# A change to a kernel

A Trainium2 kernel in raw Bass. Each change is traced through the code before it is run; then its result is given, and at the end why.

## The inputs

From the reference program:

~~~python
D_MODEL = 1024
BATCH = 1
SEQ = 512
DEPTH = 2
N_MIXERS = 4
HEAD_DIM = 64
N_HEADS = D_MODEL // HEAD_DIM
SWA_KV_HEADS = 4
SWA_WINDOW = 128
SWA_BLOCK = 128
NSA_KV_GROUPS = 2
NSA_CMP_LEN = 32
NSA_CMP_STRIDE = 16
NSA_SEL_LEN = 64
NSA_TOPK = 8
NSA_WINDOW = 512
NSA_QBLOCK = 64
NSA_FORCE_BONUS = 1.0e4
GLA_HEADS = 4
GLA_DK = D_MODEL // 2
GLA_DV = D_MODEL
GLA_GATE_RANK = 16
GLA_TAU = 16.0
GLA_CHUNK = 64
POOL_WINDOWS = (2, 4, 8, 16)
POOL_GROUP = D_MODEL // 4
MEM_LEN = 256
XATTN_HEADS = 4
FFN_DIM = 2816
DN_ALPHA = (2 * DEPTH) ** 0.25
DN_BETA = (8 * DEPTH) ** -0.25
LN_EPS = 1e-5
NEG_INF = -1e30
SWA_IN = N_HEADS * HEAD_DIM + 2 * SWA_KV_HEADS * HEAD_DIM
NSA_IN = N_HEADS * HEAD_DIM + 6 * NSA_KV_GROUPS * HEAD_DIM + 3 * N_HEADS
GLA_IN = 2 * GLA_DK + 2 * GLA_DV + GLA_GATE_RANK
kernel_name = 'hybrid_interleaved_deepnorm_macaron_block'
~~~

The reference program's inputs, by name, type and shape:

~~~text
x: float32 [1, 512, 1024]
mem: float32 [1, 256, 1024]
ln_g: float32 [2, 4, 1024]
ln_b: float32 [2, 4, 1024]
ffn1_w_gate: float32 [2, 1024, 2816]
ffn1_w_up: float32 [2, 1024, 2816]
ffn1_w_down: float32 [2, 2816, 1024]
ffn2_w_gate: float32 [2, 1024, 2816]
ffn2_w_up: float32 [2, 1024, 2816]
ffn2_w_down: float32 [2, 2816, 1024]
xattn_w_q: float32 [2, 1024, 1024]
xattn_w_kv: float32 [2, 1024, 2048]
xattn_w_o: float32 [2, 1024, 1024]
swa_w_in: float32 [1, 1024, 1536]
swa_sinks: float32 [1, 16]
swa_w_out: float32 [1, 1024, 1024]
nsa_w_in: float32 [1, 1024, 1840]
nsa_cmp_pos: float32 [1, 2, 32, 64]
nsa_cmp_w1: float32 [1, 2, 32, 64, 64]
nsa_cmp_w2: float32 [1, 2, 64, 64]
nsa_w_out: float32 [1, 1024, 1024]
gla_w_in: float32 [0, 1024, 3088]
gla_w_gate2: float32 [0, 16, 512]
gla_b_gate: float32 [0, 512]
gla_norm_g: float32 [0, 256]
gla_w_out: float32 [0, 1024, 1024]
pool_w: float32 [0, 4, 256, 256]
pool_scale: float32 [0, 1024]
~~~

## The kernel

This version passes the check below. Parts that the changes do not touch are left out, as marked.

~~~python
from contextlib import ExitStack
import numpy as np
import concourse.bass as bass
from concourse import mybir
ALU = mybir.AluOpType
ACT = mybir.ActivationFunctionType
AX = mybir.AxisListType
F32 = mybir.dt.float32
F32R = mybir.dt.float32r
I32 = mybir.dt.int32
P = 128
D = 1024
KC = D // P
SEQ = 512
NT = SEQ // P
MEM = 256
MT = MEM // P
DEPTH = 2
HEADS = 16
FFN = 2816
FPARTS = (8, 7, 7)
NCMP = SEQ // 16 - 1
CL = 32
EPS = 1e-5
ALPHA = (2 * DEPTH) ** 0.25
MASKED = -1.0e34
SLOTS = 4
SLAB = KC * P
NLN = 4 * DEPTH
assert sum(FPARTS) * P == FFN
class Stage:
    def __init__(self, kind, s0, n, x=None, part=None, nf=None, h0=None, w=None, ln=None, first=None, last=None,
                 of=None):
        self.kind, self.s0, self.n, self.x, self.part, self.nf, self.h0 = kind, s0, n, x, part, nf, h0
        self.w, self.ln, self.first, self.last, self.of = w, ln, first, last, of
        self.id = self.sem = None
class Unit:
    def __init__(self, u, b, half, head, br, i, keys, g, first, last):
        self.u, self.b, self.half, self.head, self.br = u, b, half, head, br
        self.i, self.keys, self.g, self.first, self.last = i, keys, g, first, last
class Group:
    def __init__(self, g, br, b, half, head, first):
        self.g, self.br, self.b, self.half, self.head, self.first = g, br, b, half, head, first
        self.last = first
class Block:
    def __init__(self, b, first):
        self.b, self.first, self.last, self.groups = b, first, first, 0
class Turn:
    def __init__(self, kind):
        self.kind, self.units, self.groups, self.blocks = kind, [], [], []
        self.heads = self.n = self.ng = self.nb = 0
def head_pairs(kind):
    if kind == "swa":
        return [(i, i + 4) if e == 0 else (8 + i, 12 + i) for i in range(4) for e in range(2)]
    return [(c, c + 8) for c in range(8)]
def plan():
    stages, chunks = [], []
    def stage(kind, sizes, **more):
        stages.append(Stage(kind, len(chunks), len(sizes), **more))
        chunks.extend(sizes)
    ln = 0
    def ffn(layer, which, ln):
        for part, nf in enumerate(FPARTS):
            h0 = sum(FPARTS[:part])
            stage("up", [KC] * (2 * nf), x=ln, part=part, nf=nf, h0=h0, w=(layer, which))
            stage("out", [nf] * KC, part=part, nf=nf, h0=h0, ln=ln, w=(layer, which),
                  first=part == 0, last=part == len(FPARTS) - 1, of="ffn")
# ... lines 68 to 82 left out
def attention_units(kind):
    T = Turn(kind)
# ... lines 85 to 106 left out
        block.last = len(T.units) - 1
        block.groups = len(T.groups)
        T.blocks.append(block)
    T.heads = nblocks if kind == "x" else 2 * nblocks
    T.n, T.ng, T.nb = len(T.units), len(T.groups), nblocks
    return T
def build(nc, io):
    stages, chunks = plan()
    total = len(chunks)
    with ExitStack() as ctx:
        def sb(name, shape, dt=F32):
            return ctx.enter_context(nc.sbuf_tensor(name, shape, dt))
        def sem(name):
            return ctx.enter_context(nc.semaphore(name))
        x = sb("x", [P, KC, SEQ])
        x_hi = sb("x_hi", [P, KC, SEQ], F32R)
        x_lo = sb("x_lo", [P, KC, SEQ], F32R)
        h_hi = sb("h_hi", [P, 12, SEQ], F32R)
        h_lo = sb("h_lo", [P, 12, SEQ], F32R)
        w_raw = [sb(f"w_raw{i}", [P, SLAB]) for i in range(SLOTS)]
        w_hi = [sb(f"w_hi{i}", [P, SLAB], F32R) for i in range(SLOTS)]
        w_lo = [sb(f"w_lo{i}", [P, SLAB], F32R) for i in range(SLOTS)]
        mem_hi = h_hi[:, 8:12, :].rearrange("p a b -> p (a b)").rearrange("p (k m) -> p k m", k=KC)
        mem_lo = h_lo[:, 8:12, :].rearrange("p a b -> p (a b)").rearrange("p (k m) -> p k m", k=KC)
        kvs = sb("kvs", [P, 4096])
        keysT = kvs[:, 0:2048].rearrange("p (n t) -> p n t", n=4)
        vals = kvs[:, 2048:3072].rearrange("p (n i d) -> p n i d", n=2, i=NT)
        kcmpT = kvs[:, 3072:3072 + NCMP]
        vcmp = kvs[0:NCMP, 3136:3136 + P]
        memkT = kvs[:, 0:2048].rearrange("p (c m) -> p c m", c=KC)
        memv = kvs[:, 2048:4096].rearrange("p (i d) -> p i d", i=MT)
        mem_raw = kvs[:, 0:2048].rearrange("p (k m) -> p k m", k=KC)
        wk = sb("wk", [P, 8704])
        gated = [wk[:, 512 * i:512 * (i + 1)] for i in range(2)]
        hidden = [wk[:, 1024 + 512 * i:1024 + 512 * (i + 1)] for i in range(2)]
        ysum = wk[:, 2048:2560]
        std = wk[:, 2560:3072]
        rstd = wk[:, 3072:3584]
        square = [wk[:, 3584 + 512 * i:3584 + 512 * (i + 1)] for i in range(4)]
        biasb = [wk[:, 640 * i:640 * (i + 1)] for i in range(2)]
        sS = [wk[:, 1280 + 512 * i:1280 + 512 * (i + 1)] for i in range(2)]
        prob = [wk[:, 2304 + 512 * i:2304 + 512 * (i + 1)] for i in range(2)]
        probT = [wk[:, 3328 + 512 * i:3328 + 512 * (i + 1)] for i in range(2)]
        qs = [wk[:, 4352 + 1024 * i:4352 + 1024 * (i + 1)].rearrange("p (c t) -> p c t", c=2) for i in range(2)]
        otok = [wk[:, 6400 + 1024 * i:6400 + 1024 * (i + 1)] for i in range(2)]
        otmp = wk[:, 8448:8704]
        cw1 = wk[:, 0:4096].rearrange("p (n l e) -> p n l e", n=2, l=CL)
        cblk = [wk[:, 4096 + 992 * i:4096 + 992 * (i + 1)].rearrange("p (l n) -> p l n", l=CL) for i in range(2)]
        cpos = wk[:, 6144:6208].rearrange("p (n l) -> p n l", n=2)
        cw2 = wk[:, 6208:6336].rearrange("p (n e) -> p n e", n=2)
        ch1 = [wk[:, 6336 + 32 * i:6336 + 32 * i + NCMP] for i in range(2)]
        lng = sb("lng", [P, NLN, KC])
        lnb = sb("lnb", [P, NLN, KC])
        ones = sb("ones", [P, P])
        ident = sb("ident", [P, P])
        slope_swa = sb("slope_swa", [P, HEADS])
        slope_nsa = sb("slope_nsa", [P, HEADS])
        sinks = sb("sinks", [P, HEADS])
        dist_i = sb("dist_i", [P, 896], I32)
        dist = sb("dist", [P, 896])
        eps = sb("eps", [P, 1])
        gates = sb("gates", [P, NT, 48])
        small = sb("small", [P, 96])
        negm = small[:, 0:16]
        sums = small[:, 16:32]
        sinkexp = small[:, 32:48]
        tot = small[:, 48:52]
        rinv = small[:, 52:56]
        rgate = small[:, 56:60]
        rowmax = small[:, 60:76]
        cmpmax = small[:, 76:80]
        bank = [ctx.enter_context(nc.psum_tensor(f"bank{i}", [P, 512], F32)) for i in range(8)]
        B_OT, B_PV, B_S, B_T, B_MU, B_VAR = 1, 2, 4, 6, 4, 5
        raw_landed = [sem(f"raw_landed{i}") for i in range(SLOTS)]
        hi_ready = sem("hi_ready")
        lo_ready = sem("lo_ready")
        slab_done = sem("slab_done")
        x_ready = [sem(f"x_ready{n}") for n in range(NLN)]
        x_in = sem("x_in")
        cleared = sem("cleared")
        x_hi0 = sem("x_hi0")
        consts_in = sem("consts_in")
        pool_set = sem("pool_set")
        iota_done = sem("iota_done")
# ... lines 191 to 194 left out
        out_done = sem("out_done")
        ln = {k: sem("ln_" + k) for k in ("sum", "mu", "dev", "sq", "var", "std", "rstd", "norm", "xf")}
        for n, st in enumerate(stages):
            st.id = n
# ... lines 199 to 221 left out
        def prior(st, kind=None):
            return next(s for s in reversed(stages[:st.id]) if kind is None or s.kind == kind)
        block = ctx.enter_context(nc.Block())
        def raw_count(base, i):
            return 16 * (base // SLOTS + 1) + 16 * i
        @block.sync
        def _(sp):
            def load(base, i, src):
                if base >= SLOTS:
                    sp.wait_ge(lo_ready, base - SLOTS + 1 + SLOTS * i)
                slot = base % SLOTS
                sp.dma_start(w_raw[slot][:, 0:src.shape[-1]], src).then_inc(raw_landed[slot], 16)
            runs = []
            at = {7: 0, 8: 0}
# ... lines 236 to 256 left out
        def _(pool):
# ... lines 258 to 276 left out
            pool.affine_select(out=cd, in_=cd, compare_op=ALU.is_ge, fill=MASKED, base=-31,
                               pattern=[[128, NT], [-16, 32]], channel_multiplier=1).then_inc(dist_ready, 1)
            pool.affine_select(out=dist[:, 640:896], in_=dist[:, 640:896], compare_op=ALU.is_ge, fill=MASKED,
                               base=128, pattern=[[-1, 256]], channel_multiplier=1).then_inc(dist_ready, 1)
# ... lines 281 to 283 left out
            def split(base, i, n):
                slot = base % SLOTS
                pool.wait_ge(hi_ready, base + 1 + SLOTS * i)
                pool.tensor_tensor(w_lo[slot][:, 0:n * P], w_raw[slot][:, 0:n * P],
                                   w_hi[slot][:, 0:n * P].bitcast(F32), ALU.subtract).then_inc(lo_ready, 1)
# ... lines 289 to 301 left out
        def _(act):
            def round_slab(base, i=0):
                if base >= total:
                    return
                slot = base % SLOTS
                act.wait_ge(raw_landed[slot], raw_count(base, i))
                if base >= SLOTS:
                    act.wait_ge(slab_done, base - SLOTS + 1 + SLOTS * i)
                act.activation(w_hi[slot][:], w_raw[slot][:], ACT.Copy).then_inc(hi_ready, 1)
# ... lines 311 to 322 left out
                def gate(base, i, p, q):
                    round_slab(base + 3, i)
                    act.wait_ge(slab_done, base + 1 + SLOTS * i)
                    if st.part or q >= 2:
                        act.wait_ge(z["hidden"], st.h0 + p - 1)
                    act.activation(gated[q % 2], bank[2 * (q % 2)][:], ACT.Silu).then_inc(z["gated"], 1)
                    round_slab(base + 4, i)
                def hi(p, q):
                    act.wait_ge(z["hidden"], st.h0 + p + 1)
                    act.activation(h_hi[:, bass.ds(p, 1), :].rearrange("p a t -> p (a t)"), hidden[q % 2],
                                   ACT.Copy).then_inc(z["hhi"], 1)
# ... lines 334 to 344 left out
            def out(st):
                if st is final:
                    for k in range(3, KC):
                        round_slab(st.s0 + k)
                else:
                    with act.Fori(0, 2) as i:
                        for k in range(4):
                            round_slab(st.s0 + k + 3, i)
                if st.last:
                    norm(st)
            def norm(st):
# ... lines 356 to 361 left out
                act.wait_ge(ln["var"], c0 + KC)
                act.activation(std, bank[B_VAR][:], ACT.Sqrt, bias=eps[:, 0:1]).then_inc(ln["std"], 1)
                for j in range(KC):
                    act.wait_ge(ln["norm"], c0 + j + 1)
                    b = lnb[:, st.ln, j:j + 1]
                    if st is not final:
                        act.activation(x_hi[:, j, :], x[:, j, :], ACT.Identity, bias=b)
                    act.activation(x[:, j, :], x[:, j, :], ACT.Identity, bias=b).then_inc(ln["xf"], 1)
            def mem_split(st):
                z = st.sem
                act.wait_ge(mem_in, 16 * (memload[st.id] + 1))
                act.wait_ge(slab_done, st.s0)
                act.activation(mem_hi, mem_raw, ACT.Copy).then_inc(z["memhi"], 1)
            def kv(st):
# ... lines 376 to 387 left out
                for n in range(nfeat):
# ... lines 389 to 391 left out
                    w = MEM if st.kind == "kv_x" else SEQ
                    act.activation(dst, bank[n % 4][:, 0:w], ACT.Copy).then_inc(z["aevac"], 1)
                for n in range(nfeat, st.n):
                    round_slab(st.s0 + n + 3)
                if st.kind == "kv_nsa":
                    act.wait_ge(slab_done, st.s0 + 7)
                    act.activation(gates[:], bank[2][:, 0:512].rearrange("p (i n) -> p i n", i=NT)[:, :, 0:48],
                                   ACT.Exp, scale=-1.0).then_inc(z["gexp"], 1)
                    for n in range(2):
                        act.wait_ge(z["c1"], n + 1)
                        act.activation(ch1[n], bank[4 + n][:, 0:NCMP], ACT.Gelu_apprx_tanh).then_inc(z["c1g"], 1)
                    act.wait_ge(z["c2"], 1)
                    act.activation(kcmpT, bank[6][:, 0:NCMP], ACT.Copy).then_inc(z["c2e"], 1)
                    act.wait_ge(z["c2"], 2)
                    for half in range(2):
                        act.activation(vcmp[:, 64 * half:64 * half + 64], bank[7 - 4 * half][0:NCMP, 0:64],
                                       ACT.Copy).then_inc(z["c2e"], 1)
            def attention(st):
                z = st.sem
                kind = st.kind[4:]
                T = attention_units(kind)
                nslab = 2 if kind == "x" else 1
                slopes = slope_nsa if kind == "nsa" else slope_swa
                span = slice(0, 640) if kind == "nsa" else slice(640, 896)
                def q_evac(b, i):
                    for n in range(nslab):
                        c = nslab * b.b + n
                        round_slab(st.s0 + c + 3, i)
                        act.wait_ge(slab_done, st.s0 + c + 1 + SLOTS * i)
                        act.activation(qs[b.b % 2][:, n, :], bank[0][:], ACT.Copy,
                                       scale=1 / 16 if kind == "x" else 0.125).then_inc(z["q"], 1)
                def bias(h, i):
                    if h >= 2:
                        last = max(u.u for u in T.units if u.head == h - 2)
                        act.wait_ge(z["add"], last + 1 + T.n * i)
                    act.activation(biasb[h % 2][:, 0:span.stop - span.start], dist[:, span], ACT.Copy,
                                   scale=slopes[:, bass.ds(h + T.heads * i, 1)]).then_inc(z["bias"], 1)
                def softmax_exp(u, i):
                    act.wait_ge(z["nm"], u.u + 1 + T.n * i)
                    if u.u >= 2:
                        act.wait_ge(z["t"], u.u - 1 + T.n * i)
                        if T.units[u.u - 2].br == "cmp":
                            n = sum(v.br == "cmp" for v in T.units[:u.u - 1])
                            act.wait_ge(z["csum"], n + 4 * 2 * i)
                    if u.br == "cmp":
                        dst, src = (t[u.u % 2][:, 0:P].rearrange("p (i n) -> p i n", i=NT)[:, :, 0:NCMP]
                                    for t in (prob, sS))
                        act.activation(dst, src, ACT.Exp).then_inc(z["p"], 1)
                        return
                    w = P * len(u.keys)
                    slot = 4 * (u.g % 4) + (0 if kind == "x" else u.i)
                    src = bank[B_S + u.u % 2] if kind == "x" else sS[u.u % 2]
                    act.activation(prob[u.u % 2][:, 0:w], src[:, 0:w], ACT.Exp, bias=negm[:, slot:slot + 1],
                                   accum_out=sums[:, slot:slot + 1]).then_inc(z["p"], 1)
                def sink(g, i):
                    h = T.groups[g].head
                    act.activation(sinkexp[:, 4 * (g % 4):4 * (g % 4) + 4], negm[:, 4 * (g % 4):4 * (g % 4) + 4],
                                   ACT.Exp, bias=sinks[:, bass.ds(h + T.heads * i, 1)]).then_inc(z["sink"], 1)
                def probT_evac(u, i):
                    act.wait_ge(z["t"], u.u + 1 + T.n * i)
                    if u.u >= 2:
                        act.wait_ge(z["pv"], u.u - 1 + T.n * i)
                    if u.br == "cmp":
                        act.activation(probT[u.u % 2][0:NCMP, :], bank[B_T + u.u % 2][0:NCMP, :],
                                       ACT.Copy).then_inc(z["pt"], 1)
                    else:
                        w = P * len(u.keys)
                        act.activation(probT[u.u % 2][:, 0:w], bank[B_T + u.u % 2][:, 0:w], ACT.Copy).then_inc(z["pt"], 1)
                def out_hi(b, i):
                    for n in range(nslab):
                        c = nslab * b.b + n
                        act.wait_ge(z["ot"], c + 1 + SLOTS * i)
                        act.activation(h_hi[:, bass.ds(c + SLOTS * i, 1), :].rearrange("p a t -> p (a t)"),
                                       bank[B_OT][:], ACT.Copy).then_inc(z["ohi"], 1)
                if kind != "x":
                    act.wait_ge(dist_ready, 4)
                with act.Fori(0, SLOTS * 2 // (T.nb * nslab)) as i:
                    for t in range(T.n + 8):
                        for b in T.blocks:
                            if t == max(b.first - nslab, 0):
                                q_evac(b, i)
                        if kind != "x":
                            for h in range(T.heads):
                                first = min(u.u for u in T.units if u.head == h)
                                if t == max(first - 2, 0):
                                    bias(h, i)
                        if t < T.n:
                            softmax_exp(T.units[t], i)
                            if kind == "swa" and T.units[t].last:
                                sink(T.units[t].g, i)
                        if 1 <= t <= T.n:
                            probT_evac(T.units[t - 1], i)
                        for b in T.blocks:
                            if t == b.last + 6:
                                out_hi(b, i)
            for st in stages:
                if st.kind == "up":
                    up(st)
                elif st.kind == "out":
                    out(st)
                elif st.kind.startswith("kv"):
                    kv(st)
                else:
                    attention(st)
                if st.kind == "out" and st.of == "x" and st.w[0] + 1 < DEPTH:
                    act.dma_start(mem_raw, io["mem"]).then_inc(mem_in, 16)
        @block.vector
        def _(dve):
            dve.wait_ge(iota_done, 3)
            dve.tensor_copy(dist[:, 0:512], dist_i[:, 0:512]).then_inc(dist_f, 1)
            dve.tensor_scalar(dist[:, 512:640], dist_i[:, 512:640], 15.5, None, ALU.add).then_inc(dist_f, 1)
            dve.tensor_copy(dist[:, 640:896], dist_i[:, 640:896]).then_inc(dist_f, 1)
            dve.wait_ge(consts_in, 48)
# ... lines 505 to 511 left out
                def hid(base, i, p, q):
                    dve.wait_ge(z["gated"], st.h0 + p + 1)
                    dve.wait_ge(slab_done, base + 2 + SLOTS * i)
                    if st.part or q >= 2:
                        dve.wait_ge(z["hhi"], st.h0 + p - 1)
                        dve.wait_ge(z["hlo"], st.h0 + p - 1)
                    dve.scalar_tensor_tensor(out=hidden[q % 2], in0=gated[q % 2], scalar=0.5,
                                             in1=bank[2 * (q % 2) + 1][:], op0=ALU.mult,
                                             op1=ALU.mult).then_inc(z["hidden"], 1)
                def lo(p, q):
                    dve.wait_ge(z["hhi"], st.h0 + p + 1)
                    dve.tensor_tensor(h_lo[:, bass.ds(p, 1), :].rearrange("p a t -> p (a t)"), hidden[q % 2],
                                      h_hi[:, bass.ds(p, 1), :].rearrange("p a t -> p (a t)").bitcast(F32),
                                      ALU.subtract).then_inc(z["hlo"], 1)
# ... lines 526 to 536 left out
            def out(st):
                z = st.sem
                dve.sem_inc(z["free"], 2)
                if st.last:
                    dve.memset(ysum, 0.0).then_inc(ln["sum"], 1)
                with dve.Fori(0, 2) as i:
                    for k in range(4):
# ... lines 544 to 546 left out
                        if st.first:
                            dve.scalar_tensor_tensor(out=xj, in0=xj, scalar=ALPHA, in1=bank[k % 2][:],
                                                     op0=ALU.mult, op1=ALU.add).then_inc(z["free"], 1)
                        else:
                            dve.tensor_tensor(xj, xj, bank[k % 2][:], ALU.add).then_inc(z["free"], 1)
                        if st.last:
                            dve.wait_ge(z["free"], (2 + KC) * st.part + 3 + j)
                            dve.wait_ge(ln["sum"], (KC + 1) * st.ln + 1 + j)
                            dve.tensor_tensor(ysum, ysum, xj, ALU.add).then_inc(ln["sum"], 1)
                if st.last:
                    norm(st)
# ... lines 558 to 568 left out
                def lo(j):
                    dve.wait_ge(ln["xf"], c0 + j + 1)
                    dve.tensor_tensor(x_lo[:, j, :], x[:, j, :], x_hi[:, j, :].bitcast(F32),
                                      ALU.subtract).then_inc(x_ready[st.ln + 1], 1)
# ... lines 573 to 580 left out
            def kv(st):
# ... lines 582 to 596 left out
                else:
                    dve.wait_ge(cmp_in, 96)
                    for n in range(2):
# ... lines 600 to 602 left out
                        dve.tensor_tensor(cblk[n], toks, cpos[:, n, :, None].to_broadcast([P, CL, NCMP]),
                                          ALU.add).then_inc(z["blkk"], 1)
                    for n in range(2):
                        dve.wait_ge(slab_done, st.s0 + 5 + n)
                        dve.tensor_copy(vals[:, n, :, :].rearrange("p i d -> p (i d)"), bank[n][:]).then_inc(z["devac"], 1)
                    dve.wait_ge(z["gexp"], 1)
                    dve.tensor_scalar(gates[:], gates[:], 1.0, None, ALU.add).then_inc(z["gadd"], 1)
                    dve.wait_ge(z["gadd"], 1)
                    dve.reciprocal(gates[:], gates[:]).then_inc(z["gate"], 1)
            def attention(st):
                z = st.sem
                kind = st.kind[4:]
                T = attention_units(kind)
# ... lines 616 to 618 left out
                if kind == "nsa":
                    per_turn = sum(6 if g.br == "cmp" else 3 for g in T.groups)
                def link(ins, i):
                    links[0] += 1
                    ins.then_inc(z["chain"], 1)
                    dve.wait_ge(z["chain"], links[0] + per_turn * i)
                def add(u, i):
                    dve.wait_ge(z["s"], u.u + 1 + T.n * i)
                    slot = 4 * (u.g % 4) + (0 if kind == "x" else u.i)
                    src = bank[B_S + u.u % 2]
                    if kind == "x":
                        if u.u >= 4:
                            dve.wait_ge(z["p"], u.u - 3 + T.n * i)
                        dve.reduce_max(rowmax[:, slot:slot + 1], src[:, 0:MEM], AX.X).then_inc(z["add"], 1)
                        dve.wait_ge(z["add"], u.u + 1 + T.n * i)
                        dve.tensor_scalar(negm[:, slot:slot + 1], rowmax[:, slot:slot + 1], -1.0, None,
                                          ALU.mult).then_inc(z["nm"], 1)
                        return
                    dve.wait_ge(z["bias"], u.head + 1 + T.heads * i)
                    if u.u >= 2:
                        dve.wait_ge(z["p"], u.u - 1 + T.n * i)
                    bias = biasb[u.head % 2]
                    if u.br == "cmp":
                        def blocks(t):
                            return t.rearrange("p (i n) -> p i n", i=NT)[:, :, 0:NCMP]
                        s3 = blocks(sS[u.u % 2][:, 0:P])
                        m = cmpmax
                        link(dve.tensor_tensor(s3, blocks(src[:, 0:P]), blocks(bias[:, 512:640]), ALU.add), i)
                        link(dve.tensor_reduce(m, s3, AX.X, ALU.max), i)
                        link(dve.tensor_scalar(m, m, -1.0e29, None, ALU.max), i)
                        dve.tensor_tensor(s3, s3, m[:, :, None].to_broadcast([P, NT, NCMP]),
                                          ALU.subtract).then_inc(z["nm"], 1)
                        dve.sem_inc(z["add"], 1)
                        return
                    w = P * len(u.keys)
                    b0 = (SEQ if kind == "nsa" else 256) - w
                    dve.sem_inc(cleared, 1)
                    dve.tensor_tensor_reduce(sS[u.u % 2][:, 0:w], src[:, 0:w], bias[:, b0:b0 + w], 1.0, -3.0e38,
                                             ALU.add, ALU.max, rowmax[:, slot:slot + 1]).then_inc(z["add"], 1)
                    dve.wait_ge(z["add"], u.u + 1 + T.n * i)
                    if kind == "swa":
                        dve.tensor_scalar(negm[:, slot:slot + 1], rowmax[:, slot:slot + 1],
                                          sinks[:, bass.ds(u.head + T.heads * i, 1)], -1.0,
                                          ALU.max, ALU.mult).then_inc(z["nm"], 1)
                    else:
                        dve.tensor_scalar(negm[:, slot:slot + 1], rowmax[:, slot:slot + 1], -1.0, None,
                                          ALU.mult).then_inc(z["nm"], 1)
                def cmp_sum(u, i):
                    dve.wait_ge(z["p"], u.u + 1 + T.n * i)
                    slot = 4 * (u.g % 4)
                    p3 = prob[u.u % 2][:, 0:P].rearrange("p (i n) -> p i n", i=NT)
                    dve.tensor_reduce(sums[:, slot:slot + 4], p3[:, :, 0:NCMP], AX.X, ALU.add).then_inc(z["csum"], 1)
                def finish(g, i):
                    slot = 4 * (g.g % 4)
                    src = bank[B_PV + g.g % 2]
                    dve.wait_ge(z["p"], g.last + 1 + T.n * i)
                    if kind == "x":
                        u = T.units[g.first]
                        r = rinv[:, g.g % 2:g.g % 2 + 1]
                        if g.g >= 2:
                            dve.wait_ge(z["fin"], g.g - 1 + T.ng * i)
                        link(dve.reciprocal(r, sums[:, slot:slot + 1]), i)
                        dve.wait_ge(z["pv"], u.u + 1 + T.n * i)
                        if u.first and g.b >= 2:
                            dve.wait_ge(z["ot"], 2 * (g.b - 1) + SLOTS * i)
                        dst = otok[g.b % 2].rearrange("p (i d) -> p i d", i=NT)[:, u.i, :]
                        dve.tensor_scalar(dst, src[:, 0:256], r, None, ALU.mult).then_inc(z["fin"], 1)
                        return
                    dst = otok[g.b % 2][:, 0:512].rearrange("p (i h d) -> p i h d", i=NT, h=2)[:, :, g.half, :]
                    s3 = src[:, 0:256].rearrange("p (i d) -> p i d", i=NT)
                    if kind == "swa":
                        dve.wait_ge(z["sink"], g.g + 1 + T.ng * i)
                        link(dve.tensor_tensor(tot, sums[:, slot:slot + 4], sinkexp[:, slot:slot + 4], ALU.add), i)
                        link(dve.reciprocal(rinv, tot), i)
                        r = rinv
                    else:
                        br = ("cmp", "sel", "win").index(g.br)
                        if br == 0:
                            n = sum(v.br == "cmp" for v in T.groups[:g.g + 1])
                            dve.wait_ge(z["csum"], n + 8 * i)
                            link(dve.tensor_scalar(tot, sums[:, slot:slot + 4], 1.0e-30, None, ALU.max), i)
                            link(dve.reciprocal(rinv, tot), i)
                        else:
                            link(dve.reciprocal(rinv, sums[:, slot:slot + 4]), i)
                        col = bass.ds(16 * br + g.head + T.heads * i, 1)
                        gt = gates[:, :, col].rearrange("p i a -> p (i a)")
                        link(dve.tensor_tensor(rgate, rinv, gt, ALU.mult), i)
                        r = rgate
                    dve.wait_ge(z["pv"], g.last + 1 + T.n * i)
                    if g.b >= 2 and g.first == T.blocks[g.b].first:
                        dve.wait_ge(z["ot"], g.b - 1 + SLOTS * i)
                    rb = r[:, :, None].to_broadcast([P, NT, 64])
                    if g.br in ("swa", "cmp"):
                        dve.tensor_tensor(dst, s3, rb, ALU.mult).then_inc(z["fin"], 1)
                    else:
                        t3 = otmp.rearrange("p (i d) -> p i d", i=NT)
                        link(dve.tensor_tensor(t3, s3, rb, ALU.mult), i)
                        dve.wait_ge(z["fin"], g.g + T.ng * i)
                        dve.tensor_tensor(dst, dst, t3, ALU.add).then_inc(z["fin"], 1)
                def out_lo(b, i):
                    for n in range(nslab):
                        c = nslab * b.b + n
                        dve.wait_ge(z["ohi"], c + 1 + SLOTS * i)
                        at = bass.ds(c + SLOTS * i, 1)
                        dve.tensor_tensor(h_lo[:, at, :].rearrange("p a t -> p (a t)"), bank[B_OT][:],
                                          h_hi[:, at, :].rearrange("p a t -> p (a t)").bitcast(F32),
                                          ALU.subtract).then_inc(z["olo"], 1)
                with dve.Fori(0, SLOTS * 2 // (T.nb * nslab)) as i:
                    for t in range(T.n + 8):
                        if t < T.n:
                            add(T.units[t], i)
                        if 1 <= t <= T.n and T.units[t - 1].br == "cmp":
                            cmp_sum(T.units[t - 1], i)
                        for g in T.groups:
                            if t == g.last + 3:
                                finish(g, i)
                        for b in T.blocks:
                            if t == b.last + 6:
                                out_lo(b, i)
                    assert links[0] == per_turn, (links, per_turn)
            for st in stages:
                if st.kind == "up":
                    up(st)
                elif st.kind == "out":
                    out(st)
                elif st.kind.startswith("kv"):
                    kv(st)
                else:
                    attention(st)
        @block.tensor
        def _(pe):
            def slab_ready(base, i):
                pe.wait_ge(hi_ready, base + 1 + SLOTS * i)
                pe.wait_ge(lo_ready, base + 1 + SLOTS * i)
            def product(base, dst, m_hi, m_lo, n, chunk_wait=None):
                slot = base % SLOTS
                for k in range(n):
                    if chunk_wait is not None:
                        pe.wait_ge(chunk_wait[0], chunk_wait[1] + k + 1)
                    w = slice(k * P, (k + 1) * P)
                    pe.matmul(dst, w_hi[slot][:, w], m_hi[:, k, :], start=k == 0, stop=False)
                    pe.matmul(dst, w_hi[slot][:, w], m_lo[:, k, :], start=False, stop=False)
                    last = pe.matmul(dst, w_lo[slot][:, w], m_hi[:, k, :], start=False, stop=k == n - 1)
                last.then_inc(slab_done, 1)
            def product_tok(base, dst, s_hi, s_lo, tiles):
                slot = base % SLOTS
                for i in range(tiles):
                    tok = slice(i * P, (i + 1) * P)
                    for k in range(KC):
                        w = slice(k * P, (k + 1) * P)
                        o = dst[:, i * P:(i + 1) * P]
                        pe.matmul(o, s_hi[:, k, tok], w_hi[slot][:, w], start=k == 0, stop=False)
                        pe.matmul(o, s_hi[:, k, tok], w_lo[slot][:, w], start=False, stop=False)
                        last = pe.matmul(o, s_lo[:, k, tok], w_hi[slot][:, w], start=False, stop=k == KC - 1)
                last.then_inc(slab_done, 1)
            def up(st):
                z = st.sem
                def pair(base, i, p, q):
                    for n, used in enumerate((z["gated"], z["hidden"])):
                        slab_ready(base + n, i)
                        if st.part or q >= 2:
                            pe.wait_ge(used, st.h0 + p - 1)
                        product(base + n, bank[2 * (q % 2) + n][:], x_hi, x_lo, KC,
                                (x_ready[st.x], 0) if q == 0 and n == 0 and st.part == 0 else None)
# ... lines 783 to 790 left out
            def out(st):
# ... lines 792 to 800 left out
                if st.last:
                    pe.wait_ge(pool_set, 3 + 2 * HEADS + 1)
                    pe.wait_ge(ln["sum"], (KC + 1) * (st.ln + 1))
                    pe.matmul(bank[B_MU][:], ones[:], ysum, start=True, stop=True).then_inc(ln["mu"], 1)
                    for j in range(KC):
# ... lines 806 to 851 left out
            def attention(st):
                z = st.sem
                kind = st.kind[4:]
                T = attention_units(kind)
                nslab = 2 if kind == "x" else 1
                def q_block(b, i):
                    for n in range(nslab):
                        c = nslab * b.b + n
                        slab_ready(st.s0 + c, i)
                        if c:
                            pe.wait_ge(z["q"], c + SLOTS * i)
                        product(st.s0 + c, bank[0][:], x_hi, x_lo, KC,
                                (x_ready[st.x], 0) if kind == "x" and c == 0 else None)
                def scores(u, i):
                    if u.u == T.blocks[u.b].first:
                        pe.wait_ge(z["q"], nslab * (u.b + 1) + SLOTS * i)
                    if u.u >= 2:
                        pe.wait_ge(z["p"] if kind == "x" else z["add"], u.u - 1 + T.n * i)
                    dst = bank[B_S + u.u % 2]
                    q = qs[u.b % 2]
                    r = slice(64 * u.half, 64 * u.half + 64)
                    if u.br == "cmp":
                        for n in range(NT):
                            last = pe.matmul(dst[:, 32 * n:32 * n + NCMP], q[r, 0, n * P:(n + 1) * P],
                                             kcmpT[r, :], start=True, stop=True)
                    elif kind == "x":
                        for n in range(2):
                            last = pe.matmul(dst[:, 0:MEM], q[:, n, u.i * P:(u.i + 1) * P],
                                             memkT[:, bass.ds(2 * u.b + n + 4 * i, 1), :].rearrange("p a m -> p (a m)"),
                                             start=n == 0, stop=n == 1)
                    else:
                        kt = {"sel": 0, "win": 1, "swa": u.b % 2}[u.br]
                        last = pe.matmul(dst[:, 0:P * len(u.keys)], q[r, 0, u.i * P:(u.i + 1) * P],
                                         keysT[r, kt, u.keys[0] * P:(u.keys[-1] + 1) * P], start=True, stop=True)
                    last.then_inc(z["s"], 1)
                def transposes(u, i):
                    pe.wait_ge(z["p"], u.u + 1 + T.n * i)
                    if u.u >= 2:
                        pe.wait_ge(z["pt"], u.u - 1 + T.n * i)
                    dst, src = bank[B_T + u.u % 2], prob[u.u % 2]
                    if u.br == "cmp":
                        for n in range(NT):
                            last = pe.transpose(dst[0:NCMP, n * P:(n + 1) * P], src[:, 32 * n:32 * n + NCMP], ident[:])
                    else:
                        for n in range(len(u.keys)):
                            last = pe.transpose(dst[:, n * P:(n + 1) * P], src[:, n * P:(n + 1) * P], ident[:])
                    last.then_inc(z["t"], 1)
                def values(u, i):
                    pe.wait_ge(z["pt"], u.u + 1 + T.n * i)
                    if u.first or kind == "x":
                        if u.g >= 2:
                            pe.wait_ge(z["fin"], u.g - 1 + T.ng * i)
                    dst, src = bank[B_PV + u.g % 2], probT[u.u % 2]
                    c = slice(64 * u.half, 64 * u.half + 64)
                    if u.br == "cmp":
                        for n in range(NT):
                            last = pe.matmul(dst[:, 64 * n:64 * n + 64], src[0:NCMP, n * P:(n + 1) * P], vcmp[:, c],
                                             start=True, stop=True)
                    elif kind == "x":
                        for n in range(MT):
                            last = pe.matmul(dst[:, 0:256], src[:, n * P:(n + 1) * P],
                                             memv[:, n, bass.ds(256 * u.b + 512 * i, 256)], start=n == 0, stop=n == MT - 1)
                    else:
                        v = {"sel": 0, "win": 1, "swa": u.b % 2}[u.br]
                        for n, key in enumerate(u.keys):
                            last = pe.matmul(dst[:, 64 * u.i:64 * u.i + 64], src[:, n * P:(n + 1) * P],
                                             vals[:, v, key, c], start=n == 0, stop=n == len(u.keys) - 1)
                    last.then_inc(z["pv"], 1)
                def out_transpose(b, i):
                    pe.wait_ge(z["fin"], b.groups + T.ng * i)
                    for n in range(nslab):
                        c = nslab * b.b + n
                        if c:
                            pe.wait_ge(z["olo"], c + SLOTS * i)
                        for k in range(NT):
                            width = 256 if kind == "x" else P
                            last = pe.transpose(bank[B_OT][:, k * P:(k + 1) * P],
                                                otok[b.b % 2][:, width * k + n * P:width * k + (n + 1) * P], ident[:])
                        last.then_inc(z["ot"], 1)
                before = prior(st)
                pe.wait_ge(before.sem["aevac"], {"swa": 2, "nsa": 4, "x": KC}[kind])
                pe.wait_ge(before.sem["devac"], {"swa": 2, "nsa": 2, "x": KC}[kind])
                if kind == "nsa":
                    pe.wait_ge(before.sem["c2e"], 3)
                    pe.wait_ge(before.sem["gate"], 1)
                with pe.Fori(0, SLOTS * 2 // (T.nb * nslab)) as i:
                    for t in range(T.n + 8):
                        for b in T.blocks:
                            if t == max(b.first - 2, 0):
                                q_block(b, i)
                        if t < T.n:
                            scores(T.units[t], i)
                        if 1 <= t <= T.n:
                            transposes(T.units[t - 1], i)
                        if 2 <= t <= T.n + 1:
                            values(T.units[t - 2], i)
                        for b in T.blocks:
                            if t == b.last + 5:
                                out_transpose(b, i)
            for st in stages:
                if st.kind == "up":
                    up(st)
                elif st.kind == "out":
                    out(st)
                elif st.kind.startswith("kv"):
                    kv(st)
                else:
                    attention(st)
def slabs(w):
    k, n = w.shape
    return w.reshape(k // P, P, n // P, P).transpose(2, 1, 0, 3).reshape(n // P, P, k)
def lay_out(a):
    w8, w7 = [], []
    def ffn(i, gate, up, down):
        g, u = slabs(a[gate][i]), slabs(a[up][i])
        at = 0
        for nf in FPARTS:
            w8.append(np.stack([g[at:at + nf], u[at:at + nf]], 1).reshape(2 * nf, P, D))
            d = slabs(a[down][i][at * P:(at + nf) * P])
            (w8 if nf == 8 else w7).append(d)
            at += nf
# ... lines 973 to 992 left out
    def feature_major(t, n):
        return np.ascontiguousarray(t.reshape(n, KC, P).transpose(2, 1, 0))
# ... lines 995 to 1007 left out
def kernel(**inputs):
    import concourse.bacc as bacc
    from concourse.bass_utils import run_bass_kernel_spmd
    arrays = {k: np.ascontiguousarray(v) for k, v in lay_out({k: np.asarray(v) for k, v in inputs.items()}).items()}
    nc = bacc.Bacc("TRN2", target_bir_lowering=False, num_devices=1)
    io = {k: nc.dram_tensor(k + "_dram", v.shape, mybir.dt.from_np(v.dtype), kind="ExternalInput").ap()
          for k, v in arrays.items()}
    io["out"] = nc.dram_tensor("out_dram", (P, KC, SEQ), F32, kind="ExternalOutput").ap()
    build(nc, io)
    r = run_bass_kernel_spmd(nc, [{k + "_dram": v for k, v in arrays.items()}], core_ids=[0])
    return r.results[0]["out_dram"].transpose(2, 1, 0).reshape(1, SEQ, D)
~~~

## The check

Each version is built for the chip and then run in the instruction-level simulator with its race detector on. The run must end, and the outputs must be finite and agree with the reference within bounds. A version can fail by a data race, a semaphore race, a deadlock, NaN or inf, wrong values, a read of memory that it has not written, or a refusal by the build. The simulator fills memory that was never written with NaN and refuses most reads of bytes that still belong to an earlier tile. The race detector takes semaphore waits and drains, with what follows from them, as order. Queue order serves between TensorE's matmuls and transposes, except in the row-tile case below; on another engine it does not order a compute instruction's write after an earlier compute instruction's read, whatever the distance. It also counts as data races, when nothing orders them, two engines on one PSUM bank and 32-partition quadrant, reads included; two matmuls from different row tiles of one tiling mode into one bank and quadrant; and two Pool instructions in which different Q7 cores both read or both write the same 16 partitions, the cores being counted from each operand's start partition. A wait on an engine's compute instruction covers its earlier compute instructions. Most reads of SBUF or PSUM bytes last written under another tensor's name are refused, padding included.

## Change 1, to the kernel above

~~~diff
--- before.py
+++ after.py
@@ -136,7 +136,7 @@
         memkT = kvs[:, 0:2048].rearrange("p (c m) -> p c m", c=KC)
         memv = kvs[:, 2048:4096].rearrange("p (i d) -> p i d", i=MT)
         mem_raw = kvs[:, 0:2048].rearrange("p (k m) -> p k m", k=KC)
-        wk = sb("wk", [P, 8704])
+        wk = sb("wk", [P, 9216])
         gated = [wk[:, 512 * i:512 * (i + 1)] for i in range(2)]
         hidden = [wk[:, 1024 + 512 * i:1024 + 512 * (i + 1)] for i in range(2)]
         ysum = wk[:, 2048:2560]
@@ -145,7 +145,7 @@
         square = [wk[:, 3584 + 512 * i:3584 + 512 * (i + 1)] for i in range(4)]
         biasb = [wk[:, 640 * i:640 * (i + 1)] for i in range(2)]
         sS = [wk[:, 1280 + 512 * i:1280 + 512 * (i + 1)] for i in range(2)]
-        prob = [wk[:, 2304 + 512 * i:2304 + 512 * (i + 1)] for i in range(2)]
+        prob = [wk[:, (2304, 2816, 8704)[i]:(2304, 2816, 8704)[i] + 512] for i in range(3)]
         probT = [wk[:, 3328 + 512 * i:3328 + 512 * (i + 1)] for i in range(2)]
         qs = [wk[:, 4352 + 1024 * i:4352 + 1024 * (i + 1)].rearrange("p (c t) -> p c t", c=2) for i in range(2)]
         otok = [wk[:, 6400 + 1024 * i:6400 + 1024 * (i + 1)] for i in range(2)]
@@ -166,15 +166,15 @@
         dist = sb("dist", [P, 896])
         eps = sb("eps", [P, 1])
         gates = sb("gates", [P, NT, 48])
-        small = sb("small", [P, 96])
+        small = sb("small", [P, 112])
         negm = small[:, 0:16]
-        sums = small[:, 16:32]
         sinkexp = small[:, 32:48]
         tot = small[:, 48:52]
         rinv = small[:, 52:56]
         rgate = small[:, 56:60]
         rowmax = small[:, 60:76]
         cmpmax = small[:, 76:80]
+        sums = small[:, 80:112]
         bank = [ctx.enter_context(nc.psum_tensor(f"bank{i}", [P, 512], F32)) for i in range(8)]
         B_OT, B_PV, B_S, B_T, B_MU, B_VAR = 1, 2, 4, 6, 4, 5
         raw_landed = [sem(f"raw_landed{i}") for i in range(SLOTS)]
@@ -428,21 +428,22 @@
                                    scale=slopes[:, bass.ds(h + T.heads * i, 1)]).then_inc(z["bias"], 1)
                 def softmax_exp(u, i):
                     act.wait_ge(z["nm"], u.u + 1 + T.n * i)
-                    if u.u >= 2:
-                        act.wait_ge(z["t"], u.u - 1 + T.n * i)
-                        if T.units[u.u - 2].br == "cmp":
-                            n = sum(v.br == "cmp" for v in T.units[:u.u - 1])
+                    if u.u >= 3:
+                        act.wait_ge(z["t"], u.u - 2 + T.n * i)
+                        if T.units[u.u - 3].br == "cmp":
+                            n = sum(v.br == "cmp" for v in T.units[:u.u - 2])
                             act.wait_ge(z["csum"], n + 4 * 2 * i)
                     if u.br == "cmp":
-                        dst, src = (t[u.u % 2][:, 0:P].rearrange("p (i n) -> p i n", i=NT)[:, :, 0:NCMP]
-                                    for t in (prob, sS))
+                        dst, src = (t[:, 0:P].rearrange("p (i n) -> p i n", i=NT)[:, :, 0:NCMP]
+                                    for t in (prob[u.u % 3], sS[u.u % 2]))
                         act.activation(dst, src, ACT.Exp).then_inc(z["p"], 1)
                         return
                     w = P * len(u.keys)
                     slot = 4 * (u.g % 4) + (0 if kind == "x" else u.i)
+                    ring = 16 * (u.g % 8 // 4)
                     src = bank[B_S + u.u % 2] if kind == "x" else sS[u.u % 2]
-                    act.activation(prob[u.u % 2][:, 0:w], src[:, 0:w], ACT.Exp, bias=negm[:, slot:slot + 1],
-                                   accum_out=sums[:, slot:slot + 1]).then_inc(z["p"], 1)
+                    act.activation(prob[u.u % 3][:, 0:w], src[:, 0:w], ACT.Exp, bias=negm[:, slot:slot + 1],
+                                   accum_out=sums[:, slot + ring:slot + ring + 1]).then_inc(z["p"], 1)
                 def sink(g, i):
                     h = T.groups[g].head
                     act.activation(sinkexp[:, 4 * (g % 4):4 * (g % 4) + 4], negm[:, 4 * (g % 4):4 * (g % 4) + 4],
@@ -466,23 +467,23 @@
                 if kind != "x":
                     act.wait_ge(dist_ready, 4)
                 with act.Fori(0, SLOTS * 2 // (T.nb * nslab)) as i:
-                    for t in range(T.n + 8):
+                    for t in range(T.n + 9):
                         for b in T.blocks:
-                            if t == max(b.first - nslab, 0):
+                            if t == max(b.first - 2, 0):
                                 q_evac(b, i)
                         if kind != "x":
                             for h in range(T.heads):
                                 first = min(u.u for u in T.units if u.head == h)
                                 if t == max(first - 2, 0):
                                     bias(h, i)
+                        if 2 <= t <= T.n + 1:
+                            probT_evac(T.units[t - 2], i)
                         if t < T.n:
                             softmax_exp(T.units[t], i)
                             if kind == "swa" and T.units[t].last:
                                 sink(T.units[t].g, i)
-                        if 1 <= t <= T.n:
-                            probT_evac(T.units[t - 1], i)
                         for b in T.blocks:
-                            if t == b.last + 6:
+                            if t == b.last + 7:
                                 out_hi(b, i)
             for st in stages:
                 if st.kind == "up":
@@ -665,11 +666,11 @@
                                           ALU.mult).then_inc(z["nm"], 1)
                 def cmp_sum(u, i):
                     dve.wait_ge(z["p"], u.u + 1 + T.n * i)
-                    slot = 4 * (u.g % 4)
-                    p3 = prob[u.u % 2][:, 0:P].rearrange("p (i n) -> p i n", i=NT)
+                    slot = 4 * (u.g % 8)
+                    p3 = prob[u.u % 3][:, 0:P].rearrange("p (i n) -> p i n", i=NT)
                     dve.tensor_reduce(sums[:, slot:slot + 4], p3[:, :, 0:NCMP], AX.X, ALU.add).then_inc(z["csum"], 1)
                 def finish(g, i):
-                    slot = 4 * (g.g % 4)
+                    slot = 4 * (g.g % 8)
                     src = bank[B_PV + g.g % 2]
                     dve.wait_ge(z["p"], g.last + 1 + T.n * i)
                     if kind == "x":
@@ -688,7 +689,7 @@
                     s3 = src[:, 0:256].rearrange("p (i d) -> p i d", i=NT)
                     if kind == "swa":
                         dve.wait_ge(z["sink"], g.g + 1 + T.ng * i)
-                        link(dve.tensor_tensor(tot, sums[:, slot:slot + 4], sinkexp[:, slot:slot + 4], ALU.add), i)
+                        link(dve.tensor_tensor(tot, sums[:, slot:slot + 4], sinkexp[:, 4 * (g.g % 4):4 * (g.g % 4) + 4], ALU.add), i)
                         link(dve.reciprocal(rinv, tot), i)
                         r = rinv
                     else:
@@ -724,16 +725,16 @@
                                           h_hi[:, at, :].rearrange("p a t -> p (a t)").bitcast(F32),
                                           ALU.subtract).then_inc(z["olo"], 1)
                 with dve.Fori(0, SLOTS * 2 // (T.nb * nslab)) as i:
-                    for t in range(T.n + 8):
+                    for t in range(T.n + 9):
                         if t < T.n:
                             add(T.units[t], i)
                         if 1 <= t <= T.n and T.units[t - 1].br == "cmp":
                             cmp_sum(T.units[t - 1], i)
                         for g in T.groups:
-                            if t == g.last + 3:
+                            if t == g.last + 4:
                                 finish(g, i)
                         for b in T.blocks:
-                            if t == b.last + 6:
+                            if t == b.last + 7:
                                 out_lo(b, i)
                     assert links[0] == per_turn, (links, per_turn)
             for st in stages:
@@ -888,7 +889,7 @@
                     pe.wait_ge(z["p"], u.u + 1 + T.n * i)
                     if u.u >= 2:
                         pe.wait_ge(z["pt"], u.u - 1 + T.n * i)
-                    dst, src = bank[B_T + u.u % 2], prob[u.u % 2]
+                    dst, src = bank[B_T + u.u % 2], prob[u.u % 3]
                     if u.br == "cmp":
                         for n in range(NT):
                             last = pe.transpose(dst[0:NCMP, n * P:(n + 1) * P], src[:, 32 * n:32 * n + NCMP], ident[:])
@@ -935,18 +936,18 @@
                     pe.wait_ge(before.sem["c2e"], 3)
                     pe.wait_ge(before.sem["gate"], 1)
                 with pe.Fori(0, SLOTS * 2 // (T.nb * nslab)) as i:
-                    for t in range(T.n + 8):
+                    for t in range(T.n + 9):
                         for b in T.blocks:
-                            if t == max(b.first - 2, 0):
+                            if t == max(b.first - 3, 0):
                                 q_block(b, i)
                         if t < T.n:
                             scores(T.units[t], i)
-                        if 1 <= t <= T.n:
-                            transposes(T.units[t - 1], i)
                         if 2 <= t <= T.n + 1:
-                            values(T.units[t - 2], i)
+                            transposes(T.units[t - 2], i)
+                        if 3 <= t <= T.n + 2:
+                            values(T.units[t - 3], i)
                         for b in T.blocks:
-                            if t == b.last + 5:
+                            if t == b.last + 6:
                                 out_transpose(b, i)
             for st in stages:
                 if st.kind == "up":
~~~

### Trace

1. The diff, in order.
- `wk` grows from 8704 to 9216 columns, and `small` from 96 to 112.
- `prob` becomes three buffers at 2304, 2816 and 8704.
- `sums` moves to `small[:, 80:112]`, giving eight groups of four.
- `softmax_exp` uses `prob[u.u % 3]`, waits on `t` and `csum` for unit u-3, and adds `ring` to its `sums` column.
- ACT loop: `q_evac` at `b.first - 2` for every kind, `probT_evac(t - 2)` before exp, `out_hi` at last+7.
- DVE: `cmp_sum` and `finish` index `4 * (g.g % 8)`, `finish` at last+4, `out_lo` at last+7.
- PE: `q_block` at `b.first - 3`, transposes two phases late, values three, `out_transpose` at last+6. All three loops run to `T.n + 9`.

2. Space, in bytes per partition. x, x_hi and x_lo take 49152; h_hi and h_lo 49152; the slabs 49152; kvs 16384; wk 36864. That is 200704. lng and lnb add 512, ones and ident 1024, slopes and sinks 192, dist_i and dist 7168, eps 4, gates 768, small 448. The total is 210820. The Trainium skill's SBUF page gives about 208 KiB usable, 212992. The remaining bytes, about 2,000, leave room for small padding, so the tensors fit.

3. Do `sums` writer and reader agree? Exp writes `4*(g%4) + i + 16*(g%8//4)`, which equals `4*(g%8) + i`. For g=5, i=2: 4+2+16 = 22, and `finish` reads 20:24. `cmp_sum` writes the same base. In x, g=7 writes 12+16 = 28 and `finish` reads 28. Columns 80:112 overlap neither `cmpmax` (76:80) nor anything else named. `sinkexp` is still written and read at `4*(g%4)`.

4. Can a `sums` column be overwritten too early? Eight groups separate its users. In nsa and swa, exp of group g waits `nm`, produced by a DVE instruction after `finish(g-8)`, and that wait covers the earlier DVE read. For x, eight groups fill a trip, so reuse comes only in the next trip, after ACT's `out_hi` wait on `ot`, which follows the `fin` waits on PE. Closed.

5. Is `prob[u % 3]` free? Exp(3) waits `t >= 1`, so transposes(0) has finished. Exp(u) waits `t >= u-2`, covering u-3. If u-3 was cmp, the count over `units[:u.u - 2]` includes it, and `csum` is awaited. Units 0, 1 and 2 of trip 1 have no such wait, but ACT ended trip 0 with `act.wait_ge(z["ot"], ...)`, after every transpose on PE and, through `fin`, after every `cmp_sum`. Exp writes each operand before its transpose waits `p`. Closed.

6. `probT`: evac(u) waits `pv >= u-1`, so values(u-2) is done. Bank B_T: transposes(u) waits `pt >= u-1`. Values(u) needs evac(u), now in ACT phase u+2, one before PE phase u+3. Values(u) in x also waits `fin >= u-1`; finish(u-2) is in DVE phase u+2 and needs values(u-2) from PE phase u+1. These waits point backwards in phase.

7. The x output pair: `out_transpose` n=1 waits `olo` from n=0. With units 0 to 3 in block 0, PE does this in phase 9, DVE and ACT answer in phase 10. DVE phase 10 first runs finish(6), needing values(6), which PE issues in phase 9 before `out_transpose`. ACT's last evac, unit 7, is in phase 9 and needs transposes(7), also issued by PE earlier in phase 9. This pair does not block. Block 1 uses phases 13 and 14, inside `range(17)`.

8. q for swa and nsa, one slab per block: `q_block(b)` waits `q >= b`, met by `q_evac(b-1)`, many phases earlier. `round_slab(s0+c+3)` waits for product c-1, also earlier. The rewrite of `qs[b % 2]` waits `slab_done` of product b, issued after all scores of block b-2. Closed.

9. q for x, two slabs per block. Is the shift by one phase on PE matched on ACT? Before, PE used `b.first - 2` and ACT used `b.first - nslab`, also minus 2: equal phases. Now PE uses minus 3 while ACT stays at minus 2. The body of `attention_units` is partly left out, but `memkT` index `2 * u.b + n + 4 * i` and the `256 * u.b + 512 * i` value columns fix two blocks per trip, and `u.i` over NT tiles gives four units per block, so block 1 has first = 4.

10. Trip 0 by hand.
- PE phase 0: `q_block(0)`. c=0 needs no q wait; c=1 waits `q >= 1`. ACT phase 0 runs `q_evac(0)` for both slabs, making q=2. PE then issues scores(0), s=1.
- DVE add(0) gives nm=1; ACT exp(0) gives p=1.
- PE phase 1 starts with `q_block(1)`, since `max(4 - 3, 0)` is 1. c=2 waits `q >= 2`, met. c=3 waits `q >= 3`.
- q=3 comes only from the first slab of `q_evac(1)`, in ACT phase `max(4 - 2, 0)` = 2.
- ACT in phase 1 must pass exp(1): `act.wait_ge(z["nm"], 2)`.
- nm=2 comes from DVE add(1), which waits `z["s"] >= 2`.
- s=2 comes from scores(1), which PE issues after `q_block(1)` in phase 1.

11. Could another increment open this ring? `q` is incremented only in `q_evac`, `s` only in `scores`, `nm` for x only in `add`. ACT runs its queue in order, so it cannot reach phase 2 past exp(1). The cycle is PE c=3 → ACT phase 2 → exp(1) → add(1) → scores(1) → PE. Any block length of at least 4 gives the same cycle at phase first-3, so it does not hang on the omitted body.

12. Weighing. The new `prob` and `sums` rings and the swa and nsa schedules are closed by their waits; no race was found in them. The cross-attention stage stops on every schedule at PE's wait for q=3 in its first trip. The forecast is a deadlock.

Verdict before the run: it deadlocks (chance of passing: 3 in 100).

### Result

The version deadlocked.

~~~text
DeadlockException: Deadlock detected!
simulate(): machine quiescent with 45 timeline(s) still parked — deadlock:
  core 0 I-1063: parked on SemWait { wait: SyncWait { sync_type: semaphore, id: 104, ant_name: Some("hi_ready"), wait_mode: sem_ge_reg, wait_value: None, wait_reg: Some("Pool_tmp_1060") }, receive_overhead_ns: 35 }
  core 0 I-12008: parked on SemWait { wait: SyncWait { sync_type: semaphore, id: 162, ant_name: Some("q_10"), wait_mode: sem_ge_reg, wait_value: None, wait_reg: Some("PE_tmp_12005") }, receive_overhead_ns: 29 }
~~~

## Trying a fix

Step 10 found it: PE I-12008, parked on q_10, fits `q_block`'s second-slab wait; Pool's I-1063 on hi_ready starves behind the stopped ACT. The printed message names two of 45 timelines. ACT's `q_evac` must move with PE to first-3 for x, keeping first-2 elsewhere.

~~~diff
--- before.py
+++ after.py
@@ -470,5 +470,5 @@
                     for t in range(T.n + 9):
                         for b in T.blocks:
-                            if t == max(b.first - 2, 0):
+                            if t == max(b.first - 1 - nslab, 0):
                                 q_evac(b, i)
                         if kind != "x":
~~~

For x both sides now serve block 1 in phase 1, so q=3 comes before exp(1), and `slab_done` guards the copy. ACT enters that phase after exp(0), which needs only scores(0). The early write of `qs[1]` follows a product issued after its old readers. No space or count changes. The remaining risk is a race in the longer pipeline, hidden by the deadlock; the waits traced for `prob`, `sums` and the banks make that unlikely. Chance of passing: 88 in 100.

The patched version passed the check.

The run confirms that the patch cures the fault and that the deadlock is gone; the patched version was not run on a chip. It keeps the whole change. On ACT, cross-attention's exp of unit 1 now stands behind both evacuations of block 1; before the patch, exp of unit 2 did. Another place to mend (not run) is PE's `q_block`, returned to first-2 for x alone, which would take back the earlier products there.

## Why change 1 failed

Two engines that hand one buffer back and forth inside a stage must both reach that stage without either needing the other's later work; the rule follows from `bank[0]`, the waits on `q` and each queue's order. Before the change both sides stood at minus 2 for x, and the evacuation preceded the phase's exp.

A chip would hang too (not run): the ring follows from the code's waits, the Trainium skill's TensorE page says the ScalarE queue is strict FIFO, and its hang page names unsatisfiable semaphore waits as a usual cause.

The trace in hindsight. The forecast was right. Step 9 found the mismatched phases, and steps 10 and 11 closed the ring; these decided it, and they hold. The space total recounts to 210820 bytes, with about 2,000 left. Step 9 infers four units per block while the body of `attention_units` is partly left out; step 11 removes that dependence for any length of at least 4. The pass of the patched version, which differs in one line, supports steps 2 to 8 on space, the `prob` and `sums` rings and the output pair, as far as this check goes.

To carry over. When one engine's stage in a software pipeline is moved a phase earlier, check each partner that must answer in the middle of that stage, as with two products sharing one bank. Its answer must stand in its own queue before any wait that depends on the first engine's later work.
